# A change to a kernel

A Trainium2 kernel in raw Bass. Each change is traced through the code before it is run; then its result is given, and at the end why.

## The inputs

From the reference program:

~~~python
D_MODEL = 1024
BATCH = 1
SEQ = 512
DEPTH = 2
GRID_W = 64
EPS = 1e-6
Q_BLOCK = 128
ROPE_THETA = 10000.0
NEG_INF = -1e30
N_GROUPS = 4
GROUP_WIDTH = D_MODEL // N_GROUPS
MIX_WIDTH = N_GROUPS * GROUP_WIDTH
D_FF = 256 * ((8 * D_MODEL // 3 + 255) // 256)
NA_HEAD_DIM = 64
NA_HEADS = GROUP_WIDTH // NA_HEAD_DIM
NA_KH = 8
NA_KW = 16
MLA_HEADS = 4
MLA_V = GROUP_WIDTH // MLA_HEADS
MLA_NOPE = 64
MLA_ROPE = 32
MLA_Q_RANK = D_MODEL // 4
MLA_KV_RANK = D_MODEL // 8
DIFF_HEADS = 4
DIFF_V = GROUP_WIDTH // DIFF_HEADS
DIFF_QK = DIFF_V // 2
GQA_HEADS = 4
GQA_KV_HEADS = 2
GQA_DIM = GROUP_WIDTH // GQA_HEADS
T5_BUCKETS = 32
T5_MAX_DIST = 128
A_IN = 3 * NA_HEADS * NA_HEAD_DIM
B_IN = MLA_Q_RANK + MLA_KV_RANK + MLA_ROPE
C_IN = 3 * DIFF_HEADS * DIFF_V
D_IN = (GQA_HEADS + 2 * GQA_KV_HEADS) * GQA_DIM
IN_WIDTH = A_IN + B_IN + C_IN + D_IN
IN_SPLITS = [A_IN, A_IN + B_IN, A_IN + B_IN + C_IN]
DEPTH_2 = 1
D_MIX = D_MODEL
D_GROUP = D_MIX // 4
HEAD_DIM = 64
def setup_inputs(seed=0):
    out = dict(first_inputs(seed))
    for name, value in second_inputs(seed + 1).items():
        if name != "x":
            out[name + "_2"] = value
    return out
def setup_inputs(seed=0):
    import zlib
    import numpy as np
    out = dict(_drawn_inputs(seed))
    spreads = {}
    factors = {'na_q_norm': 2.801,
     'na_k_norm': 3.006,
     'mla_q_lat_norm': 3.06,
     'mla_q_norm': 3.273,
     'mla_k_norm': 2.911,
     'diff_q_norm': 3.804,
     'diff_k_norm': 3.815,
     'gqa_q_norm': 3.039,
     'b_forget_2': 46.28,
     'rwkv_w2_2': 8.0,
     'rwkv_a0_2': 4.501,
     'rwkv_a2_2': 4.441,
     'rwkv_ln_g_2': 5.867,
     'rwkv_ln_b_2': 8.0,
     'lru_conv_b_2': 4.053,
     'lru_b_a_2': 64.0,
     'lru_b_x_2': 50.524}
    for name, (base, spread) in spreads.items():
        noise = np.random.default_rng([zlib.crc32(name.encode()), seed]).standard_normal(out[name].shape)
        drawn = base * np.exp(spread * noise) if base else spread * noise
        out[name] = jnp.asarray(drawn.astype(out[name].dtype))
    for name, factor in factors.items():
        out[name] = (out[name] * factor).astype(out[name].dtype)
    return out
~~~

## The kernel

This version passes the check below. Parts that the changes do not touch are left out, as marked.

~~~python
from contextlib import ExitStack
import numpy as np
import concourse.bass as bass
from concourse import mybir
F32 = mybir.dt.float32
F32R = mybir.dt.float32r
ALU = mybir.AluOpType
ACT = mybir.ActivationFunctionType
AX = mybir.AxisListType
P = 128
D = 1024
S = 512
# ... lines 13 to 18 left out
KD = D // P
KF = F // P
T = S // P
HEADS = 4
HD = G // HEADS
NA_KH, NA_KW = 8, 16
NOPE, ROPE = 64, 32
QKD = NOPE + ROPE
Q_RANK, KV_RANK = D // 4, D // 8
DQK = HD // 2
# ... lines 29 to 38 left out
PW = 256
# ... lines 40 to 42 left out
N_FFN = 2 * N_HALF
IN_BLOCKS = [[(NA_QK, 2 * PW)], [(GQ_QK, 2 * PW)], [(C_Q, B_IN)], [(DF_QK, 2 * PW)], [(NA_V, PW), (DF_V, PW)]]
IN_WIDTH = [sum(w for _, w in pieces) for pieces in IN_BLOCKS]
assert sum(IN_WIDTH) == IN_W and G == PW == Q_RANK and max(IN_WIDTH) == 2 * PW
N_IN = 2 * len(IN_BLOCKS)
N_PROJ = N_IN * T
N_COPY = len(IN_BLOCKS) * T
KB = KD // 2
PAN_IN = N_FFN
PAN_LAT = PAN_IN + N_IN
PAN_OUT = PAN_LAT + 1
PAN_FFN2 = PAN_OUT + D // PW
N_PAN = PAN_FFN2 + N_FFN
assert KH % 2 and KD % 2 == 0
# ... lines 57 to 64 left out
for _name, _n in (("mla_q_norm", QKD), ("mla_k_norm", QKD), ("gqa_q_norm", HD), ("gqa_k_norm", HD),
                  ("diff_lambda", 4 * DQK), ("lambda_init", 1), ("one_less_init", 1)):
    ROWS[_name] = sum(n for _, n in ROWS.values()), _n
N_ROWS = sum(n for _, n in ROWS.values())
SEGS = [(NA_QK, 0, 8, HD), (C_Q, 8, 1, Q_RANK), (C_Q + Q_RANK, 9, 1, KV_RANK), (DF_QK, 10, 16, DQK),
# ... lines 70 to 73 left out
def attention_pairs():
    tiles = range(T)
    na, mla = ([(m, i, (h, h + 1)) for h in (0, 2) for i in tiles] for m in ("na", "mla"))
    gqa = [("gqa", i, (h, h + 2)) for h in (0, 1) for i in tiles]
    diff = [("diff", i, (2 * h, 2 * h + 1)) for h in range(HEADS) for i in tiles]
    pairs = list(na)
    for n in range(2 * T):
        pairs += [diff[n], gqa[n]]
    rest, last = diff[2 * T:], list(mla)
# ... lines 83 to 86 left out
PAIRS = attention_pairs()
N_P = len(PAIRS)
DIFF = [p for p, x in enumerate(PAIRS) if x[0] == "diff"]
MIXERS = ["na", "gqa", "diff", "mla"]
MIX_AT = {"na": 0, "mla": 1, "diff": 2, "gqa": 3}
TILE_END = {m: [max(p for p, x in enumerate(PAIRS) if x[0:2] == (m, i)) for i in range(T)] for m in MIXERS}
FIRST = {m: min(p for p, x in enumerate(PAIRS) if x[0] == m) for m in MIXERS}
RING = 3
TURN_LAG, MIX_LAG = 2, 3
OUT_SPLIT = N_P - 3
GN_ROOT, GN_SCALE, GN_TURN = MIX_LAG + 1, MIX_LAG + 2, MIX_LAG + 4
GROUPS = {"na": SEGS[0:1], "gqa": SEGS[4:5], "lat": SEGS[1:3], "diff": SEGS[3:4]}
# ... lines 99 to 112 stand in the diff
N_TURNED = len(TURNS)
TURN_FREED = {"up": "up", "na": "turn", "lat": "turn", "diff": "turn", "gqa": "turn", "mla": "turn"}
N_TP = sum(TURN_FREED.get(k) == "turn" for k, _, _ in TURNS)
TURNS_BY_STEP = {}
for _n, (_, _, _at) in enumerate(TURNS):
# ... lines 118 to 124 stand in the diff
    return k if rest == 0 and 0 <= k < n else None
def turn_at(kind, j):
    return [x[0:2] for x in TURNS].index((kind, j))
def turns_freed(n):
    kinds = [TURN_FREED.get(k, "y") for k, _, _ in TURNS[0:n + 1]]
    return kinds[n], kinds.count(kinds[n])
def turn_bank(n):
    kind, j, _ = TURNS[n]
    return {"na": j % 2, "lat": j % 2, "diff": j % 2, "y diff": 1 - j, "y mla": 1 - j}.get(kind, 1)
# ... lines 134 to 157 left out
IN2_STEPS = [(n, kind, at, t) for n, (kind, at) in enumerate(IN2_KINDS)
             for t in range({"tok": T, "lora": 1}.get(kind, 2))]
# ... lines 160 to 164 left out
LORA_STEP = next(m for m, x in enumerate(IN2_STEPS) if x[1] == "lora")
def in2_step(kind, at, t=1):
    return next(m for m, x in enumerate(IN2_STEPS) if x[1:] == (kind, at, t))
# ... lines 168 to 199 left out
def at_layer(l, per_layer, n):
    return l * per_layer + n
# ... lines 202 to 207 left out
def build_program(nc, A, out):
    ctx = ExitStack()
    with ctx:
# ... lines 211 to 221 left out
        h_hi = sb("h_hi", [P, KD, S], F32R)
        h_lo_at = place[0]
        h_lo = sb("h_lo", [P, KD, S], F32R)
# ... lines 225 to 262 left out
        total = sb("total", [P, 8])
        share = sb("share", [P, 8])
        ratio = sb("ratio", [P, 1])
        lam = sb("lam", [P, 4])
        junk = sb("junk", [P, G])
        gain_rope = sb("gain_rope", [P, 2, T, 2 * ROPE])
        rope_ms = sb("rope_ms", [P, T])
        proj = wide[:, 0:T * IN_W].rearrange("p (t n) -> p t n", t=T)
        x_tok = wide[:, 0:T * D].rearrange("p (t n) -> p t n", t=T)
        qk_T = work[:, :].rearrange("p (j s) -> p j s", j=KF)
        DF_T, GQ_T, MQ_T, LAT_T, NA_T = 0, 4, 16, 16, 18
        assert LAT_T * S >= 4 * PAN and NA_T + 4 == KF
        def mk_tile(l):
            return 8 + 4 * (slot(l, PAN_OUT) == 0)
        lat_T = [qk_T[:, LAT_T, :], qk_T[:, LAT_T + 1, :], wide[:, T * IN_W:T * IN_W + S]]
        mix_rows = mixed[:, :, :, :].rearrange("p a t n -> p (a t n)").rearrange("p (j s) -> p j s", j=4)
        silu, hid_full = probs, probsT
        x_gain = mix_rows[:, 0:2, :]
        sq_sum, rstd = mix_rows[:, 2, :], mix_rows[:, 3, :]
        sq_row, diag = probs, probsT[:, 0, :]
        sq_next, sq_next_row = rstd, probsT
# ... lines 284 to 292 left out
        assert KEY_ROPE + T * ROPE <= KF * S
# ... lines 294 to 298 left out
        banks = ctx.enter_context(nc.psum_tensor("bank", [P, 8 * S], F32))
        bank = [banks[:, b * S:(b + 1) * S] for b in range(8)]
# ... lines 301 to 310 left out
        def value_half(mixer, h):
            return {"na": h % 2, "diff": h // 2 % 2, "gqa": h // 2, "mla": 1}[mixer] * HD
        def pair_probs(p):
            if p % RING == 2:
                return late_hi if p < FIRST["diff"] else qk_T[:, KF - 2:KF]
# ... lines 316 to 318 left out
        def mix_of(mixer):
            if mixer == "gqa":
                return spare_hi[:, 2:4].rearrange("p a s -> p (a s)").rearrange("p (t n) -> p t n", t=T)
            return mixed[:, mixer == "diff"]
        def mix_gain(mixer, j):
            return col("diff_subln") if mixer == "diff" else col(mixer + "_beta", j)
# ... lines 325 to 365 left out
        y_split = sem("y_split")
        y_free = sem("y_free")
# ... lines 368 to 373 left out
        proj_copied = sem("proj_copied")
# ... lines 375 to 379 left out
        turned = sem("turned")
# ... lines 381 to 389 left out
        probs_ready = sem("probs_ready")
# ... lines 391 to 398 left out
        out_done = sem("out_done")
# ... lines 400 to 543 left out
        def parts(at, k, n, a=0):
            return [w[:, at, a:a + k * n].rearrange("p (k n) -> p k n", k=k) for w in (w_hi, w_lo)]
# ... lines 546 to 549 left out
        def slot(l, i):
            return at_layer(l, N_PAN, i) % 2
# ... lines 552 to 565 left out
        def _(sp):
# ... lines 567 to 572 left out
            def take(l, i, more=0):
                sp.wait_ge(split_ready[slot(l, i)], used(l, i, more) + 1)
# ... lines 575 to 580 left out
            def load_down(l, f, i, half, d, more=0):
                take(l, i, more)
                w = w_down[f][l].rearrange("(k p) n -> p k n", p=P)
                for a, b in ((0, KH // 2), (KH // 2, KH)):
                    sp.dma_start(raw[:, slot(l, i), a * P:b * P].rearrange("p (k n) -> p k n", k=b - a),
                                 w[:, half * KH + a:half * KH + b, bass.ds(d * P, P)]).then_inc(raw_loaded[slot(l, i)], 16)
            def load_columns(l, i, w, pieces, k0=0, kn=KD):
# ... lines 588 to 591 left out
                for a, m in pieces:
                    step = kn // 2 if len(pieces) == 1 else kn
                    for k in range(0, kn, step):
                        sp.dma_start(to[:, k:k + step, o:o + m], k_rows(w, l)[:, k0 + k:k0 + k + step, a:a + m])\
                            .then_inc(raw_loaded[slot(l, i)], 16)
# ... lines 597 to 615 left out
            for l in range(DEPTH):
# ... lines 617 to 621 left out
                sp.dma_start(uq, k_rows(A["mla_w_uq"], l)).then_inc(raw_loaded[slot(l, PAN_LAT)], 16)
                sp.dma_start(ukv, A["mla_w_ukv"][l]).then_inc(raw_loaded[slot(l, PAN_LAT)], 16)
# ... lines 624 to 665 left out
        def _(pe):
# ... lines 667 to 684 left out
            def spread_roots(n, both):
                pe.wait_ge(diag_ready, n + 1)
                for b, d in ((MISC + 1, diag), (MISC, diag_in)) if both else ((MISC + 1, diag),):
                    for t in range(T):
                        cut = slice(t * P, (t + 1) * P)
# ... lines 690 to 705 left out
            def split(l, i, more=0):
                pe.wait_ge(split_ready[slot(l, i)], used(l, i, more) + 2)
            def gate_up(l, i, b, g, more=0, ready=None, between=None):
                split(l, i, more)
                pe.wait_ge(pair_free, g + 1)
                for j in range(2):
                    last = product(bank[2 * b + j][:, :], w_parts(slot(l, i), KD, P, slice(None), j * D), h_parts(), KD,
                                   ready if j == 0 else None)
                    if j == 0 and between is not None:
                        between()
                last.then_inc(gate_up_done, 1)
            def first_gate_up():
# ... lines 718 to 720 left out
                product(bank[0][:, :], w_parts(0, KD, P, slice(None)), h_parts(), KD, 0)
                split(0, 0)
                pe.wait_ge(x_copied_dve, 1)
                product(bank[1][:, :], w_parts(0, KD, P, slice(None), D), h_parts(), KD).then_inc(gate_up_done, 1)
# ... lines 725 to 727 left out
            def down(l, i, b, d, hid_count, more=0):
                split(l, i, more)
                pe.wait_ge(down_added, d + 1)
                product(bank[MIXED + b][:, :], w_parts(slot(l, i), KH, P, slice(None)),
                        [lambda k, x=x: x[:, k, :] for x in (hid_hi, hid_lo)], KH, hid=hid_count).then_inc(down_done, 1)
            def ffn(l, f):
                c = 0 if f == 1 else 2
                for half in range(2):
                    first, g = ffn_first(f, half), hid_at(l, f, half)
                    if half == 0:
# ... lines 738 to 742 left out
                        spread_roots(q, next_ is not None)
# ... lines 744 to 753 left out
            def project(l):
                for n in range(N_IN):
                    i, w, (block, part) = PAN_IN + n, IN_WIDTH[n // 2], divmod(n, 2)
                    for t in range(T):
                        if n == NA_TURN_PANEL + t // 2:
                            turn(l, t)
                        if n == LAT_TURN_PANEL + t // 2:
# ... lines 761 to 766 stand in the diff
                        product(bank[t][:, 0:w], h_parts(slice(t * P, (t + 1) * P), part * KB),
                                w_parts(slot(l, i), KB, w, slice(None)), KB,
                                operand(l, 1) + part * KB if block == 0 and t == 0 else None,
                                begin=(part == 0), end=(part == 1)).then_inc(proj_done, 1)
                        if m == 2:
                            sums_of_squares(norm_at(l, MIX_NORM))
            def turn(l, n):
                kind, t, _ = TURNS[n]
                behind = turn_behind(n)
                if behind is not None:
                    freed, count = turns_freed(behind)
                    pe.wait_ge({"turn": turn_copied, "up": up_copied, "y": y_split}[freed],
                               at_layer(l, {"turn": N_TP, "up": 2 * T, "y": 2 * len(MIXERS)}[freed], count))
                if kind in ("y diff", "y mla") and turn_bank(n) == 0:
                    pe.wait_ge(mix_taken, at_layer(l, N_P, N_P))
                b = bank[MISC + turn_bank(n)]
                if kind == "up":
                    latents_up(l, b, *divmod(t, 2)).then_inc(turned, 1)
                    return
                if kind in GROUPS:
                    order = list(GROUPS).index(kind)
                    pe.wait_ge(prepared, at_layer(l, (len(GROUPS) + 2) * T, order * T + t + 1))
                    a, m = GROUPS[kind][0][0], {"lat": 3, "gqa": 3}.get(kind, 4)
                    parts = [proj[:, t, a + j * P:a + (j + 1) * P] for j in range(m)]
                elif kind == "mla":
                    pe.wait_ge(prepared, at_layer(l, (len(GROUPS) + 2) * T, len(GROUPS) * T + t + 1))
                    a = (MQ_AT, MK_AT)[t % 2]
                    parts = [proj[:, t // 2, a + h * QKD:a + (h + 1) * QKD] for h in range(HEADS)]
                else:
                    mixer = MIXERS.index(kind[2:])
                    pe.wait_ge(gn_scaled, at_layer(l, len(MIXERS), mixer + 1))
                    parts = [mix_of(kind[2:])[:, i, t * P:(t + 1) * P] for i in range(T)]
                for j, part in enumerate(parts):
                    last = pe.transpose(b[0:part.shape[1], j * P:(j + 1) * P], part, ident[:, :])
                last.then_inc(turned, 1)
            def latents_up(l, b, t, j):
                if t == 0 and j == 0:
                    pe.wait_ge(raw_loaded[slot(l, PAN_LAT)], (used(l, PAN_LAT) + 1) * 32)
                    pe.wait_ge(turn_copied, at_layer(l, N_TP, turns_freed(turn_at("diff", T - 1))[1]))
# ... lines 806 to 808 left out
                for k in range(2):
                    last = pe.matmul(b[:, 0:HEADS * QKD], lat_T[k][:, t * P:(t + 1) * P], uq[:, k, :],
                                     start=(k == 0), stop=(k == 1))
                return last
            def operands(l, mixer, h, i):
                cut = slice(i * P, (i + 1) * P)
                if mixer == "na":
                    q, k, b, n = NA_T + h // 2, NA_T + 2 + h // 2, h % 2 * HD, HD
                elif mixer == "diff":
                    q, k, b, n = DF_T + h // 4, DF_T + 2 + h // 4, h % 4 * DQK, DQK
                elif mixer == "gqa":
                    q, k, b, n = GQ_T + h % 2, GQ_T + 2, h // 2 * HD, HD
                else:
                    q, k, b, n = MQ_T + h, mk_tile(l) + h, 0, QKD
                return qk_T[b:b + n, q, cut], qk_T[b:b + n, k, :]
            def values(mixer, h, t):
                a = {"na": NA_V + h // 2 * P, "diff": DF_V + h // 4 * P, "gqa": GQ_V, "mla": KV_AT + h * P}[mixer]
                return proj[:, t, a + value_half(mixer, h):a + value_half(mixer, h) + HD]
            def weigh(to, share, value, begin, end):
                for half in range(2):
# ... lines 829 to 837 stand in the diff
                            pe.wait_ge(probs_ready, at_layer(l, 2 * N_P, 2 * (p - 1)))
                        if p == FIRST[mixer]:
                            last = turn_at(mixer, 2 * T - 1 if mixer == "mla" else T - 1)
                            pe.wait_ge(turn_copied, at_layer(l, N_TP, turns_freed(last)[1]))
                        for j, h in enumerate(heads):
                            q, k = operands(l, mixer, h, i)
                            pe.matmul(bank[SCORE + 2 * (p % 2) + j], q, k, start=True, stop=True).then_inc(scores_done, 1)
                    p = step - TURN_LAG
                    if 0 <= p < N_P:
                        single = PAIRS[p][0] == "diff"
                        if single:
                            pe.wait_ge(pair_ready, at_layer(l, len(DIFF), DIFF.index(p) + 1))
                        else:
                            pe.wait_ge(probs_ready, at_layer(l, 2 * N_P, 2 * (p + 1)))
                        if p:
                            pe.wait_ge(probsT_ready, at_layer(l, N_P, p))
# ... lines 854 to 859 left out
                    if 0 <= p < N_P:
                        pe.wait_ge(probsT_ready, at_layer(l, N_P, p + 1))
                        if p:
                            pe.wait_ge(mix_taken, at_layer(l, N_P, p))
                        else:
                            pe.wait_ge(turn_copied, at_layer(l, N_TP, turns_freed(turn_at("diff", T - 1))[1]))
                        mixer, i, heads = PAIRS[p]
                        for j in (1,) if mixer == "diff" else (0, 1):
                            for t in range(T):
                                o = j * P + value_half(mixer, heads[j])
                                last = weigh(bank[PAIR_MIXED][:, o:o + HD], pair_probsT(p)[:, j, t * P:(t + 1) * P],
                                             values(mixer, heads[j], t), t == 0, t == T - 1)
# ... lines 872 to 905 stand in the diff
                    if d % 2 == 0:
                        split(l, PAN_OUT + d // 2)
                    pe.wait_ge(out_added, at_layer(l, KD, d - 3))
                    products(d, range(KD), True, True)
            def out2_product(d, ks, terms, begin=False, end=False):
                i = slot(DEPTH, PAN2_OUT + d * P // PW)
                hi, lo = parts(i, KD, PW)
                cut = slice(d % 2 * P, (d % 2 + 1) * P)
                for k in ks:
                    for w, h in [((hi, h_hi), (hi, h_lo), (lo, h_hi))[n] for n in terms]:
                        last = pe.matmul(out2_bank(d), w[:, k, cut], h[:, k, :], start=begin and k == ks[0] and h is h_hi and w is hi,
                                         stop=end and k == ks[-1] and w is lo)
                return last
            for l in range(DEPTH):
# ... lines 920 to 926 stand in the diff
                    if t == 0:
                        split(DEPTH, n)
                    if m == PE_BESIDE["gates"][0]:
                        pe.wait_ge(small_loaded, 16 * 10)
                    if m >= 4:
                        if m - 4 in IN2_TOK:
                            pe.wait_ge(in2_tok, IN2_TOK.index(m - 4) + 1)
                        else:
                            pe.wait_ge(in2_feat, IN2_FEAT.index(m - 4) + 1)
                    ready = OPERAND_2 if m == 0 else None
                    if kind == "tok":
                        last = product(bank[m % 4][:, 0:G], h_parts(slice(t * P, (t + 1) * P)),
                                       w_parts(slot(DEPTH, n), KD, G, slice(None)), KD, ready)
                    else:
                        last = product(bank[m % 4][:, :], w_parts(slot(DEPTH, n), KD, P if kind == "lora" else G,
                                                                  slice(t * P, (t + 1) * P)), h_parts(), KD, ready)
# ... lines 943 to 948 left out
            def turn_tokens(n, parts, b):
                for j, part in enumerate(parts):
                    last = pe.transpose(bank[b][:, j * P:(j + 1) * P], part, ident[:, :])
                last.then_inc(turn2, 1)
            def lru_gate_products(ct):
# ... lines 954 to 957 left out
                for g, name in enumerate(("w_a", "w_x")):
                    for par in range(2):
                        rows_ = slice(par * HD, (par + 1) * HD)
# ... lines 961 to 963 left out
            def rwkv_rates(ct):
# ... lines 965 to 969 left out
                cut = slice(ct * P, (ct + 1) * P)
                for g in range(2):
                    rows_ = slice(g * RW_LORA, (g + 1) * RW_LORA)
                    last = pe.matmul(bank[MISC + g][:, :], small("lora_w")[rows_, cut], rw_lora[rows_, :],
# ... lines 974 to 1009 left out
            def fox():
                pe.wait_ge(in2_tok, len(IN2_TOK))
                pe.wait_ge(in2_feat, len(IN2_FEAT))
                for step in range(N_FOX + 3):
                    u = step
                    if u < N_FOX:
                        pair, i = FOX_UNITS[u]
                        n, cut = (i + 1) * P, slice(i * P, (i + 1) * P)
# ... lines 1018 to 1050 left out
            def stick():
                for step in range(N_STICK + 2):
# ... lines 1053 to 1093 left out
                    if step in (1, 2):
                        j = step - 1
                        pe.wait_ge(gated, 1)
                        if j:
                            pe.wait_ge(y_split, at_layer(DEPTH, 2 * len(MIXERS), 1))
# ... lines 1099 to 1101 left out
            def rwkv_turn(m):
                t, second = divmod(m, 2)
                cut = slice(t * P, (t + 1) * P)
# ... lines 1105 to 1110 left out
            def rwkv_pairs(e, right, b):
                for ci in range(2):
                    for pair in range(2):
                        for half in range(2):
                            t0 = (2 * e + ci) * P + half * HD
                            cut, rows_ = slice(t0, t0 + HD), slice(half * HD, (half + 1) * HD)
# ... lines 1117 to 1251 left out
            early, late = [0, 1, 2, 3, 6, 7], [4, 5]
            pe.wait_ge(lru_done, 2)
            pe.wait_ge(y_split, at_layer(DEPTH, 2 * len(MIXERS), 4))
            pe.wait_ge(hi_ready[slot(DEPTH, PAN2_OUT)], used(DEPTH, PAN2_OUT) + 1)
# ... lines 1256 to 1263 left out
            pe.wait_ge(y_split, at_layer(DEPTH, 2 * len(MIXERS), 6))
# ... lines 1265 to 1274 left out
            def turn_out(half):
                pe.wait_ge(y_scaled, (half + 1) * KD // 2)
                for t in range(T):
# ... lines 1278 to 1280 left out
                    if half and b in OUT_BANKS[0]:
                        pe.wait_ge(y_copied[0], OUT_BANKS[0].index(b) + 1)
# ... lines 1283 to 1289 left out
        def _(act):
            def split(l, i, n, more=0):
                at = slot(l, i)
                act.wait_ge(raw_loaded[at], (used(l, i, more) + 1) * 32)
                act.copy(w_hi[:, at, 0:n], raw[:, at, 0:n]).then_inc(hi_ready[at], 1)
# ... lines 1295 to 1303 left out
            def first_part(first, k, x):
                act.wait_ge(gain_ready, first + k + 1)
                act.copy(h_hi[:, k, :], x).then_inc(h_hi_ready, 1)
# ... lines 1307 to 1313 left out
            def norm_root(n, next_=None):
                act.preload_act_table_set("natural_log_exp_and_others")
                act.wait_ge(mean_ready, n + 1)
                inverse_root((rstd_tok if next_ is None else rstd_x)[:, :], mean_sq[:, :]).then_inc(rstd_ready, 1)
# ... lines 1318 to 1323 left out
            def hid_part(g, b, at):
                act.wait_ge(hid_whole, g + 1)
                act.copy(hid_hi_flat[:, at], hid_full[:, b, :]).then_inc(hid_hi_ready, 1)
# ... lines 1327 to 1332 left out
            def ffn(l, f):
                for half in range(2):
# ... lines 1335 to 1338 left out
                    def tile(j, i, next_):
                        at = bass.ds(i * (2 * S) + j * S, S) if i is not None else slice(j * S, (j + 1) * S)
                        turn_ = 0 if i is None else i * 2
                        more = 0 if i is None else i
# ... lines 1343 to 1375 left out
            def project(l):
                norm_root(norm_at(l, MIX_NORM))
                act.drain()
                for n in range(N_IN):
                    block, part = divmod(n, 2)
                    for t in range(T):
                        if n == NA_TURN_PANEL + t // 2:
                            turn_copy(l, t)
                        if n == LAT_TURN_PANEL + t // 2:
                            turn_copy(l, T + t)
                    for g in GROUPS:
# ... lines 1387 to 1392 stand in the diff
                            last = act.activation(proj[:, t, a:a + w], bank[t][:, o:o + w], ACT.Copy, scale=rstd_tok[:, t:t + 1])
                            o += w
                        last.then_inc(proj_copied, 1)
                    if n + 2 < N_IN:
                        act.wait_ge(proj_done, at_layer(l, N_PROJ, (n + 1) * T))
                        split(l, PAN_IN + n + 2, KB * IN_WIDTH[(n + 2) // 2])
                    for g in GROUPS:
                        if n == GROUP_PANEL[g]:
                            squares(l, g)
            def out_splits(l, first, done, count, after, finish):
                for c in range(2, D // PW + (2 if after is None else 1)):
                    if c < D // PW or after is not None:
                        act.wait_ge(done, count + (c - 1) * (PW // P))
                        split(l, first + c if c < D // PW else after + c - D // PW, PAN)
                    for j in range(PW // P):
                        finish((c - 2) * (PW // P) + j)
            def ffn2_operand(l):
                for k in range(KD):
                    if k < KD - 1:
                        act.wait_ge(y_free, at_layer(l, KD - 1, k + 1))
                    else:
                        act.wait_ge(out_done, at_layer(l, KD, KD))
# ... lines 1415 to 1419 left out
            def squares(l, g):
                order = list(GROUPS).index(g)
# ... lines 1422 to 1427 left out
            def seg_roots(l, g):
                order = list(GROUPS).index(g)
                act.wait_ge(seg_mean, at_layer(l, len(GROUPS), order + 1))
                inverse_root(group_of(seg_rs, g), group_of(seg_ms, g)).then_inc(seg_root, 1)
            def turn_copy(l, n):
                kind, t, _ = TURNS[n]
                act.wait_ge(turned, at_layer(l, N_TURNED, n + 1))
                whole = bank[MISC + turn_bank(n)]
                if kind == "up":
                    t, j = divmod(t, 2)
                    a, w = ((MQ_AT, HEADS * QKD), (KV_AT, HEADS * P))[j]
                    act.copy(proj[:, t, a:a + w], whole[:, 0:w])
                    if t >= 2:
                        act.wait_ge(lat_summed, at_layer(l, T, t - 1))
                    x, to = whole[:, 0:w], lat_squares(t, j)
                    if j:
                        x = x.rearrange("p (h n) -> p h n", h=HEADS)[:, :, 0:NOPE]
                        to = to.rearrange("p (h n) -> p h n", h=HEADS)
                    act.activation(to, x, ACT.Square).then_inc(up_copied, 1)
                    return
                b = whole[:, :].rearrange("p (j s) -> p j s", j=4)
                cut = slice(t * P, (t + 1) * P)
                if kind == "lat":
                    for j in range(2):
                        act.activation(lat_T[j][:, cut], b[:, j, :], ACT.Copy, scale=col("mla_q_lat_norm", j))
                    last = act.activation(lat_T[2][:, cut], b[:, 2, :], ACT.Copy, scale=col("mla_kv_lat_norm"))
                elif kind == "gqa":
                    last = act.copy(qk_T[:, GQ_T:GQ_T + 3, cut], b[:, 0:3, :])
                elif kind == "mla":
                    o = mk_tile(l) if t % 2 else MQ_T
                    last = act.activation(qk_T[0:QKD, o:o + HEADS, t // 2 * P:(t // 2 + 1) * P], b[0:QKD], ACT.Copy,
                                          scale=col(("mla_q_col", "mla_k_col")[t % 2])[0:QKD])
                else:
                    o = NA_T if kind == "na" else DF_T
                    act.activation(qk_T[:, o:o + 2, cut], b[:, 0:2, :], ACT.Copy, scale=col(kind + "_q_norm"))
                    last = act.activation(qk_T[:, o + 2:o + 4, cut], b[:, 2:4, :], ACT.Copy, scale=col(kind + "_k_norm"))
                last.then_inc(turn_copied, 1)
            def attention(l):
                act.wait_ge(lam_dots, at_layer(l, 1, 1))
                act.activation(lam[:, 0:2], lam[:, 0:2], ACT.Exp).then_inc(lam_exps, 1)
                for step in range(N_STEPS + 3):
                    for n in TURNS_BY_STEP.get(step - 1, []):
                        if TURNS[n][0] in TURN_FREED:
                            turn_copy(l, n)
# ... lines 1472 to 1474 left out
                    if 0 <= p < N_P:
                        act.wait_ge(probs_turned, at_layer(l, N_P, p + 1))
                        if p >= 2:
                            act.wait_ge(mix_done, at_layer(l, N_P, p - 1))
                        if PAIRS[p][0] == "diff":
                            last = act.copy(pair_probsT(p)[:, 1, :], bank[PAIR_TURNED + 1])
                        else:
                            last = act.copy(pair_probsT(p), two_banks(PAIR_TURNED))
                        last.then_inc(probsT_ready, 1)
                    p = step
                    if p < N_P:
                        turned_score = -1.0 if PAIRS[p][0] in ("na", "diff") else 1.0
                        for j in range(2):
                            act.wait_ge(max_ready, at_layer(l, 2 * N_P, 2 * p + j + 1))
                            act.activation(pair_probs(p)[:, j, :], bank[SCORE + 2 * (p % 2) + j], ACT.Exp,
                                           bias=top[:, p % 2, j:j + 1], scale=turned_score,
                                           accum_out=total[:, 2 * (p % 4) + j:2 * (p % 4) + j + 1]).then_inc(probs_ready, 1)
                    if step == UP + 2 * T:
                        act.nop().then_inc(hi_ready[slot(l, PAN_LAT)], 1)
                    if step == ML_ROOT:
                        act.wait_ge(lat_mean, at_layer(l, 1, 1))
                        inverse_root(lat_rs[:, :, :], lat_ms[:, :, :]).then_inc(lat_root, 1)
                    for n, mixer in enumerate(MIXERS):
                        if step == TILE_END[mixer][-1] + GN_ROOT:
                            act.wait_ge(gn_mean, at_layer(l, len(MIXERS), n + 1))
                            heads = slice(0, HEADS if mixer == "diff" else 1)
                            inverse_root(mix_rs[:, n % 2, :, heads], mix_ms[:, n % 2, :, heads]).then_inc(gn_root, 1)
                    if step == OUT_SPLIT:
                        split(l, PAN_OUT, PAN)
                    if step == N_STEPS:
                        act.wait_ge(scores_done, at_layer(l, 2 * N_P, 2 * N_P))
                        split(l, PAN_OUT + 1, PAN)
            def y_first_part(l, n):
                mixer, j = TURNS[n][0][2:], TURNS[n][1]
                act.wait_ge(turned, at_layer(l, N_TURNED, n + 1))
                act.activation(h_hi[:, 2 * MIX_AT[mixer] + j, :], bank[MISC + turn_bank(n)], ACT.Copy,
# ... lines 1511 to 1514 left out
            def first_hi(k):
                act.wait_ge(x_turned, k + 1)
                act.activation(h_hi[:, k, :], bank[k][:, :], ACT.Copy, scale=first_gain[:, k:k + 1]).then_inc(h_hi_ready, 1)
            def first_copy(k):
                act.wait_ge(h_ready, k + 1)
                act.copy(xT[:, k, :], bank[k][:, :]).then_inc(x_copied_act, 1)
# ... lines 1521 to 1525 left out
            act.copy(w_hi[:, 0, 0:D], raw[:, 0, 0:D]).then_inc(first_gate_hi, 1)
# ... lines 1527 to 1531 left out
            act.copy(w_hi[:, 0, D:PAN], raw[:, 0, D:PAN]).then_inc(hi_ready[0], 1)
# ... lines 1533 to 1554 left out
            def project2():
                norm_root(norm_at(DEPTH - 1, NEXT_NORM), DEPTH - 1)
                act.wait_ge(diag_ready, spread_at(DEPTH - 1, NEXT_NORM) + 1)
                for m, (n, kind, at, t) in enumerate(IN2_STEPS):
# ... lines 1559 to 1567 left out
                    if kind == "feat" and at == SG_T and t == 1:
                        act.wait_ge(in2_feat, IN2_FEAT.index(m) + 1)
# ... lines 1570 to 1601 left out
            def lru_first_parts():
                for ct in range(2):
                    act.wait_ge(lru_done, ct + 1)
                    act.copy(h_hi[:, 6 + ct, :], lru_y[:, ct, :]).then_inc(lru_hi, 1)
# ... lines 1606 to 1638 left out
            def fox():
                for step in range(N_FOX + 3):
                    u = step - 2
                    if 0 <= u < N_FOX:
# ... lines 1643 to 1646 left out
                        act.copy(fox_pT[u % 2][:, :, 0:n], two_banks(4)[:, :, 0:n]).then_inc(fox_T, 1)
# ... lines 1648 to 1659 left out
                    if 0 <= m < 2 * T:
# ... lines 1661 to 1664 left out
                        act.copy(y[:, t, :], bank[7][:, G:2 * G]).then_inc(turn2_copied, 1)
            def stick():
                for step in range(N_STICK + 2):
# ... lines 1668 to 1684 left out
                    if step in (1, 2):
                        act.wait_ge(turn2, TURN2_FOX + step)
                        act.copy(h_hi[:, step - 1, :], bank[7][:, :]).then_inc(y_hi_ready, 1)
            def stick_first_parts():
                for pair in range(2):
                    act.wait_ge(sb_taken, pair + 1)
                    act.copy(h_hi[:, 2 + pair, :], sb_gated[:, pair, :]).then_inc(y_hi_ready, 1)
            def out_first_parts():
                for j in range(2):
                    act.wait_ge(turn2, TURN2_OUT + j + 1)
                    act.copy(h_hi[:, 4 + j, :], bank[MISC + j][:, :]).then_inc(y_hi_ready, 1)
# ... lines 1696 to 1708 left out
            def rwkv():
                for e in range(2):
                    act.wait_ge(fromv_done, e + 1)
                    act.copy(from_v[:, e, :], bank[MISC + e][:, :]).then_inc(fromv_ready, 1)
                for v in range(1, LEVELS):
                    for e in range(2):
                        act.wait_ge(level_u[e], v + 1)
                        act.copy(level_U[:, e, :], bank[LEVEL_U[e]][:, :]).then_inc(level_u_ready[e], 1)
# ... lines 1717 to 1744 left out
        def _(dve):
# ... lines 1746 to 1753 left out
            def split(l, i, n, more=0):
                at = slot(l, i)
                dve.wait_ge(hi_ready[at], used(l, i, more) + 1)
                dve.tensor_tensor(w_lo[:, at, 0:n], raw[:, at, 0:n], w_hi[:, at, 0:n].bitcast(F32), ALU.subtract)\
                    .then_inc(split_ready[at], 1)
# ... lines 1759 to 1761 left out
            def second_part(first, k, x):
                dve.wait_ge(h_hi_ready, first + k + 1)
                dve.tensor_tensor(h_lo[:, k, :], x, h_hi[:, k, :].bitcast(F32), ALU.subtract).then_inc(h_ready, 1)
# ... lines 1765 to 2005 left out
            def mla_key_rope(l):
                dve.wait_ge(proj_copied, at_layer(l, N_COPY, N_COPY))
# ... lines 2008 to 2045 left out
            def prepare(l, step):
# ... lines 2047 to 2054 left out
                if step == UP + 2 * T + 1:
                    dve.wait_ge(hi_ready[slot(l, PAN_LAT)], used(l, PAN_LAT) + 1)
                    dve.nop().then_inc(split_ready[slot(l, PAN_LAT)], 1)
# ... lines 2058 to 2065 left out
            def subtract_maps(l, p):
                a = 2 * (p % 4)
                dve.wait_ge(probs_ready, at_layer(l, 2 * N_P, 2 * (p + 1)))
# ... lines 2069 to 2076 left out
            def maxima(l, p):
                mixer, i, heads = PAIRS[p]
                if mixer in ("gqa", "mla"):
                    dve.wait_ge(scores_done, at_layer(l, 2 * N_P, 2 * (p + 1)))
# ... lines 2081 to 2083 left out
                for j, h in enumerate(heads):
                    dve.wait_ge(scores_done, at_layer(l, 2 * N_P, 2 * p + j + 1))
# ... lines 2086 to 2088 left out
            def take_mixed(l, p):
# ... lines 2090 to 2093 left out
                if mixer == "diff":
                    h, half = heads[0] // 2, value_half(mixer, heads[0])
                    dve.wait_ge(mix_done, at_layer(l, N_P, p + 1))
# ... lines 2097 to 2101 left out
                dve.wait_ge(mix_done, at_layer(l, N_P, p + 1))
# ... lines 2103 to 2110 left out
            def mix_sums(n, mixer, i):
# ... lines 2112 to 2119 left out
                if i == T - 1:
                    dve.drain()
                    parts = HEADS if mixer == "diff" else 1
                    mean_square(ms[:, :, 0:parts], G // parts).then_inc(gn_mean, 1)
# ... lines 2124 to 2129 left out
            def y_second_part(l, n):
                mixer, j = TURNS[n][0][2:], TURNS[n][1]
                k = 2 * MIX_AT[mixer] + j
                dve.wait_ge(y_hi_ready, at_layer(l, 2 * len(MIXERS), 2 * MIXERS.index(mixer) + j + 1))
                dve.scalar_tensor_tensor(h_lo[:, k, :], bank[MISC + turn_bank(n)], mix_gain(mixer, j),
                                         h_hi[:, k, :].bitcast(F32), ALU.mult, ALU.subtract).then_inc(y_split, 1)
            def attention(l):
                dve.wait_ge(bias_ready, at_layer(l, 1, 1))
                for step in range(N_STEPS + 3):
# ... lines 2139 to 2158 left out
                    for n, mixer in enumerate(MIXERS):
# ... lines 2160 to 2166 left out
                        if i == 0:
                            dve.wait_ge(gn_root, at_layer(l, len(MIXERS), n + 1))
# ... lines 2169 to 2176 left out
            def mix_out(l):
                def add(d):
                    dve.wait_ge(out_done, at_layer(l, KD, d + 1))
                    dve.tensor_tensor(xT[:, d, :], xT[:, d, :], bank[d % 4][:, :], ALU.add).then_inc(out_added, 1)
                    dve.drain()
                    gained(operand(l, 2), d, x_gains[:, d, :], col("ffn2_norm", d))
                def part(k):
                    second_part(operand(l, 2), k, x_gains[:, k, :])
                n = norm_at(l, FFN2_NORM)
                for d in range(KD - 1):
                    add(d)
                    if d in (1, 3):
                        split(l, PAN_OUT + 2 + d // 2, PAN)
                        add_square(n, d - 1)
                        add_square(n, d)
                    if d == 5:
                        split(l, PAN_FFN2, PAN)
                    if d in (4, 5):
                        add_square(n, d)
                for k in range(KD - 2):
                    part(k)
                add(KD - 1)
                part(KD - 2)
                add_square(n, KD - 2)
                part(KD - 1)
                add_square(n, KD - 1)
                split(l, PAN_FFN2 + 1, PAN)
                dve.drain()
                dve.nop().then_inc(x_ready, 1)
# ... lines 2206 to 2281 left out
            def turned_part(j, k, b):
                n = {0: 0, 4: 4}[k] + j
                dve.wait_ge(y_hi_ready, at_layer(DEPTH, 2 * len(MIXERS), n + 1))
                dve.tensor_tensor(h_lo[:, k + j, :], bank[b][:, :], h_hi[:, k + j, :].bitcast(F32), ALU.subtract)\
                    .then_inc(y_split, 1)
            def stick_second_part(pair):
                dve.wait_ge(y_hi_ready, at_layer(DEPTH, 2 * len(MIXERS), 2 + pair + 1))
                dve.tensor_tensor(h_lo[:, 2 + pair, :], sb_gated[:, pair, :], h_hi[:, 2 + pair, :].bitcast(F32), ALU.subtract)\
                    .then_inc(y_split, 1)
# ... lines 2291 to 2601 left out
def small_tables():
# ... lines 2603 to 2607 left out
    parts = {"levels": np.concatenate(levels, 1), "strict_T": s < t, "incl_T": s <= t, "eye": s == t,
# ... lines 2609 to 2684 left out
~~~

## The check

Each version is built for the chip and then run in the instruction-level simulator with its race detector on. The run must end, and the outputs must be finite and agree with the reference within bounds. A version can fail by a data race, a semaphore race, a deadlock, NaN or inf, wrong values, a read of memory that it has not written, or a refusal by the build. The simulator fills memory that was never written with NaN and refuses most reads of bytes that still belong to an earlier tile.

## Change 1, to the kernel above

~~~diff
--- before.py
+++ after.py
@@ -99,14 +99,16 @@
 GROUP_PANEL = {"na": 1, "gqa": 3, "lat": 5, "diff": 7}
 NA_TURN_PANEL = GROUP_PANEL["na"] + 4
 LAT_TURN_PANEL = GROUP_PANEL["lat"] + 3
+DIFF_TURN_PANEL = GROUP_PANEL["diff"] + 2
+assert DIFF_TURN_PANEL == N_IN - 1
 GQ_TURN = 2
 UP = GQ_TURN + T
 ML_SUM = UP + 2
 ML_ROOT = ML_SUM + 2 * T
-ML_SCALE = ML_ROOT
+ML_SCALE = ML_ROOT + 1
 ML_TURN = ML_SCALE + 1
 TURNS = ([("na", t, None) for t in range(T)] + [("lat", t, None) for t in range(T)] +
-         [("diff", t, t // 2) for t in range(T)] + [("gqa", t, GQ_TURN + t) for t in range(T)] +
+         [("diff", t, None) for t in range(T)] + [("gqa", t, GQ_TURN + t) for t in range(T)] +
          [("up", m, UP + m) for m in range(2 * T)] + [("mla", m, ML_TURN + m) for m in range(2 * T)] +
          [("y " + m, j, TILE_END[m][-1] + GN_TURN + j) for m in MIXERS for j in range(2)])
 TURNS.sort(key=lambda x: -1 if x[2] is None else x[2])
@@ -118,7 +120,7 @@
     TURNS_BY_STEP.setdefault(_at, []).append(_n)
 N_STEPS = TILE_END["mla"][-1] + GN_TURN
 assert GQ_TURN + T <= FIRST["gqa"] and ML_TURN + 2 * T <= FIRST["mla"] and FIRST["diff"] > 2
-assert all(len(x) == (2 if TURNS[x[0]][0] == "diff" else 1) for at, x in TURNS_BY_STEP.items() if at is not None)
+assert all(len(x) == 1 for at, x in TURNS_BY_STEP.items() if at is not None)
 assert TILE_END["na"][-1] + GN_TURN + 1 < FIRST["mla"] + MIX_LAG
 def nth(step, first, every, n):
     k, rest = divmod(step - first, every)
@@ -761,6 +763,9 @@
                             turn(l, T + t)
                     split(l, i)
                     for t in range(T):
+                        if n == DIFF_TURN_PANEL and t in (1, 3):
+                            turn(l, 2 * T + t - 1)
+                            turn(l, 2 * T + t)
                         m = n * T + t
                         if part == 0 and block:
                             pe.wait_ge(proj_copied, at_layer(l, N_COPY, (block - 1) * T + t + 1))
@@ -829,9 +834,33 @@
                     last = pe.matmul(to[half * HD:(half + 1) * HD], share[:, half * HD:(half + 1) * HD], value, start=begin, stop=end)
                 return last
             def attention(l):
-                pe.wait_ge(proj_copied, at_layer(l, N_COPY, N_COPY))
+                early = [2 * MIX_AT[m] + j for m in MIXERS[:-1] for j in range(2)]
+                late = [2 * MIX_AT[MIXERS[-1]] + j for j in range(2)]
+                def products(d, ks, begin, end):
+                    hi, lo = parts(slot(l, PAN_OUT + d * P // PW), KD, PW)
+                    cut = slice(d * P % PW, d * P % PW + P)
+                    for k in ks:
+                        if d < 4:
+                            y = MIXERS.index(next(m for m in MIXERS if MIX_AT[m] == k // 2))
+                            pe.wait_ge(y_split, at_layer(l, 2 * len(MIXERS), 2 * y + k % 2 + 1))
+                        for w, h in ((hi, h_hi), (hi, h_lo), (lo, h_hi)):
+                            last = pe.matmul(bank[d % 4], w[:, k, cut], h[:, k, :], start=(begin and k == ks[0] and w is hi and h is h_hi),
+                                             stop=(end and k == ks[-1] and w is lo))
+                        if d == KD - 1 and k < KD - 1:
+                            last.then_inc(y_free, 1)
+                    if end:
+                        last.then_inc(out_done, 1)
                 for step in range(N_STEPS):
                     p = step
+                    if p < 2:
+                        pe.wait_ge(proj_copied, at_layer(l, N_COPY, N_COPY - 2 * (1 - p)))
+                    if p == N_P + 1:
+                        pe.wait_ge(probs_ready, at_layer(l, 2 * N_P, 2 * (N_P - 1)))
+                        split(l, PAN_OUT)
+                        products(0, early[0:4], True, False)
+                    if p == N_P + 2:
+                        pe.wait_ge(probs_ready, at_layer(l, 2 * N_P, 2 * N_P))
+                        products(1, early[0:4], True, False)
                     if p < N_P:
                         mixer, i, heads = PAIRS[p]
                         if p >= 2:
@@ -872,34 +901,16 @@
                         last.then_inc(mix_done, 1)
                     for n in TURNS_BY_STEP.get(step, []):
                         turn(l, n)
-            def mix_out(l):
-                early = [2 * MIX_AT[m] + j for m in MIXERS[:-1] for j in range(2)]
-                late = [2 * MIX_AT[MIXERS[-1]] + j for j in range(2)]
-                def products(d, ks, begin, end):
-                    hi, lo = parts(slot(l, PAN_OUT + d * P // PW), KD, PW)
-                    cut = slice(d * P % PW, d * P % PW + P)
-                    for k in ks:
-                        if d < 4:
-                            y = MIXERS.index(next(m for m in MIXERS if MIX_AT[m] == k // 2))
-                            pe.wait_ge(y_split, at_layer(l, 2 * len(MIXERS), 2 * y + k % 2 + 1))
-                        for w, h in ((hi, h_hi), (hi, h_lo), (lo, h_hi)):
-                            last = pe.matmul(bank[d % 4], w[:, k, cut], h[:, k, :], start=(begin and k == ks[0] and w is hi and h is h_hi),
-                                             stop=(end and k == ks[-1] and w is lo))
-                        if d == KD - 1 and k < KD - 1:
-                            last.then_inc(y_free, 1)
-                    if end:
-                        last.then_inc(out_done, 1)
-                pe.wait_ge(probs_ready, at_layer(l, 2 * N_P, 2 * N_P))
-                split(l, PAN_OUT)
                 for d in range(2):
-                    products(d, early, True, False)
+                    products(d, early[4:], False, False)
+                split(l, PAN_OUT + 1)
+                products(2, early, True, False)
                 for n in TURNS_BY_STEP[N_STEPS] + TURNS_BY_STEP[N_STEPS + 1]:
                     turn(l, n)
-                split(l, PAN_OUT + 1)
-                products(2, early, True, False)
+                products(3, early[0:3], True, False)
                 for d in range(2):
                     products(d, late, False, True)
-                products(3, early, True, False)
+                products(3, early[3:], False, False)
                 for d in range(2, 4):
                     products(d, late, False, True)
                 for d in range(4, KD):
@@ -920,7 +931,6 @@
                 ffn(l, 1)
                 project(l)
                 attention(l)
-                mix_out(l)
                 ffn(l, 2)
             def project2():
                 for m, (n, kind, at, t) in enumerate(IN2_STEPS):
@@ -1387,6 +1397,9 @@
                         if n == GROUP_PANEL[g] + 1:
                             seg_roots(l, g)
                     for t in range(T) if part else ():
+                        if n == DIFF_TURN_PANEL and t in (1, 3):
+                            turn_copy(l, 2 * T + t - 1)
+                            turn_copy(l, 2 * T + t)
                         act.wait_ge(proj_done, at_layer(l, N_PROJ, n * T + t + 1))
                         o = 0
                         for a, w in IN_BLOCKS[block]:
~~~

### Trace

1. Hunks, in order.
   - Constants: `DIFF_TURN_PANEL = 9`, with an assert. `ML_SCALE` moves one step later. The `diff` turns lose their attention steps.
   - The step assert now demands one turn per step.
   - PE `project`: inside panel 9, turns 8 and 9 come before t=1, and turns 10 and 11 before t=3. They use banks MISC and MISC+1 and `turned`.
   - PE `attention`: the output products move inside. The `proj_copied` wait is split over steps 0 and 1. Products 0 and 1 begin at steps N_P+1 and N_P+2 in banks 0 and 1.
   - The tail of `mix_out` becomes the tail of `attention`. Product 3 is cut into [0:3] and [3:]. The call to `mix_out` goes.
   - ACT `project`: matching `turn_copy` calls in panel 9, which write `qk_T` tiles 0..3 and increment `turned`/`turn_copied`.

2. Constants. `GROUP_PANEL["diff"]` is 7, so the new value is 9. `N_IN` is 2*5 = 10, so the assert holds. The stable sort puts all None entries first: na 0..3, lat 4..7, diff 8..11. `turn(l, 2*T + t - 1)` at t=1 names 8 and then 9, and at t=3 names 10 and 11. Indices agree on PE and ACT, so `turned` and `turn_copied` keep their numbering.

3. Could the split `proj_copied` wait let a score overwrite an unread projection bank? Step 0 waits for N_COPY-2, meaning t=0 and t=1 of panel 9 are copied, and writes banks 0 and 1. Step 1 waits for N_COPY and writes banks 2 and 3. The banks match; closed. The value rows are first read at p=0's mix, later than step 1.

4. Do PE and ACT block each other in panel 9? PE issues product t=0, turns 8 and 9, products t=1 and t=2, turns 10 and 11, then product t=3. ACT copies t=0, copies turns 8 and 9, copies t=1 and t=2, copies turns 10 and 11, then copies t=3. Turn 8 reuses the bank of lat 2, whose copy comes at the top of panel 9. Turn 10 reuses turn 8's bank, copied at t=1. No cycle appears between these two. Turn 8 also waits `prepared` = 3*4+1 from DVE, and the DVE lines that give it are left out. ACT does `seg_roots` for diff in panel 8, so its input exists by then.

5. Early output products. N_P is 8+8+16+8 = 40. Step 41 waits `probs_ready` for 78 in the layer: pair 38, banks 0 and 1, has been read by ACT, and DVE's maxima precede its exponentials. Product 0 begins in bank 0. Step 42 waits for all 80 and begins bank 1. Each group starts once with k=0 and continues with `begin=False`. Its bank has no other group meanwhile, so the written bits survive.

6. Does `products` at step 41 wait on something PE has yet to issue? `early` is [0,1,6,7,4,5], and early[0:4] is na and gqa. The y turns of na come before the first mla mix by an assert. gqa pairs finish within the first 24 pairs, so their turns at TILE_END+7 come well before 41. The ACT split of `PAN_OUT` is at step 37. Closed.

7. Tail. Banks 0 and 1 add k=4,5, bank 2 takes all of `early`, then the mla turns, then bank 3 takes [6's predecessors] 0,1,6, the late parts of 0 and 1, and 7,4,5 for bank 3. Every k appears once for each d: 0,1,6 and 7,4,5 plus late 2,3. `out_done` comes in order 0,1,2,3. The sums are whole.

8. Now what the early ACT copies overwrite. `turn_copy` for diff writes `qk_T[:, o:o + 2, cut]` and `o+2:o+4` with o = `DF_T` = 0, thus `work` tiles 0..3, columns t*128 on. Are those bytes free in panel 9? The code says `assert LAT_T * S >= 4 * PAN`. With PAN = 8*256 = 2048 this is 8192 >= 8192. So tiles 0..15 of `work` coincide with four panels of weights, and only tiles from 16 may be written while projection weights live. LAT_T = 16 and NA_T = 18 are exactly the tiles written during `project`.

9. Which weights? `mk_tile(l)` is 8 when `PAN_OUT` is in slot 1 and 12 when in slot 0. The mla keys therefore dodge the slot of a panel split at step 37. That makes tiles 8..11 slot 0 and tiles 12..15 slot 1 of one split array, and tiles 0..3 and 4..7 slots 0 and 1 of the other: `w_hi` and `w_lo` with [P, 2, PAN]. Could tiles 0..7 be `raw` instead? Output weights must be loaded to `raw` ahead of the split, and lat weights occupy a `raw_loaded` slot while diff operands live, so that reading fits poorly. The allocation lines themselves are left out.

10. Slots by layer. `slot(l, i)` = (l*N_PAN + i) % 2. `PAN_IN` = 2*N_HALF is even, and N_PAN = 2*N_FFN + 15 is odd. Layer 0, panel 9: odd, slot 1, tiles 4..7 and 12..15. The diff copies hit slot 0, holding panel 8, whose products ended before the `proj_done` of panel 9, t=0, which ACT has met. Layer 0 is clean.

11. Layer 1, panel 9: N_PAN + PAN_IN + 9 is even, slot 0. Its width is 512 and KB = 4, so it fills 4*512 = 2048 columns, precisely tiles 0..3. ACT, after `proj_done` for t=0 and `turned` for 8, writes tiles 0..3 at columns 0:128, then 128:256. PE has by then issued turn 9 and goes on to product t=1, reading `w_parts(slot(l, i), KB, w, ...)` from the same slot. Is there a wait between them? For block 4, part 1 the condition `part == 0 and block` is false, and PE waits on none of ACT's diff copies before products t=1 and t=2. Turn 10 waits on ACT only to protect its bank. The engines are independent and only semaphores order them, as the Trainium skill's architecture overview states.

12. In the earlier code the diff copies stood in ACT's `attention`, and PE's diff turns followed the full projection, so every weight read had ended. The move removes that order and adds no slot-dependent tile for `DF_T`. Values would be damaged too, since t=2 and t=3 would multiply by diff operands, but the unordered access comes first.

13. Weighing: banks, counts, turn order and split sums close. The layer 1 write of tiles 0..3 against PE's reads of slot 0 is unordered on every schedule, given the layout drawn from the two printed lines. The unseen DVE order for `prepared` leaves a smaller chance of a hang. The forecast is a data race.

Verdict before the run: it fails with a data race (chance of passing: 17 in 100).

### Result

The version failed with a data race.

~~~text
RaceCondition: Single-core race (core 0)
WRITE(work_56) without proper synchronization with prior op READ(w_hi_57) which is PE instruction #6955, but this WRITE is only synchronized with PE instructions through #6948.
Prior Instruction I-5091 :  PE Matmult out=[dt.float32@bank_set+512:[[4096, 128], [1, 512]]] in=[dt.float32r@w_hi_57_set:[[4096, 128], [1, 512]], dt.float32r@h_lo_51_set+2176:[[4096, 128], [1, 128]]] start_tensor_calc=False stop_tensor_calc=False tile_size=(128, 128) tile_position=(0, 0) 
Current Instruction I-11073 : ACT Activation wait:S[turned]>=49 out=[dt.float32@work_56_set:[[11264, 128], [512, 2], [1, 128]]] in=[dt.float32@bank_set+3072:[[4096, 128], [1, 256]], 0, dt.float32@cols_70_set+29:[[40, 128], [1, 1]], 0] func=ActivationFunctionType.Copy 
~~~

## Trying a fix

Step 11 found this. `turned` >= 49 is layer 1's turn 8 (40 + 9), writing `work_56` from offset 0; PE #6955 reads `w_hi_57` for t=1 (`h_lo` offset 2176 = 4*512 + 128). Diff copies need all of panel 9's `proj_done`; turns 10 and 11 must therefore follow its products.

~~~diff
--- before.py
+++ after.py
@@ -764,7 +764,7 @@
                     split(l, i)
                     for t in range(T):
-                        if n == DIFF_TURN_PANEL and t in (1, 3):
-                            turn(l, 2 * T + t - 1)
-                            turn(l, 2 * T + t)
+                        if n == DIFF_TURN_PANEL and t == 1:
+                            turn(l, 2 * T)
+                            turn(l, 2 * T + 1)
                         m = n * T + t
                         if part == 0 and block:
@@ -776,4 +776,6 @@
                         if m == 2:
                             sums_of_squares(norm_at(l, MIX_NORM))
+                for t in (2, 3):
+                    turn(l, 2 * T + t)
             def turn(l, n):
                 kind, t, _ = TURNS[n]
@@ -1398,7 +1400,8 @@
                             seg_roots(l, g)
                     for t in range(T) if part else ():
-                        if n == DIFF_TURN_PANEL and t in (1, 3):
-                            turn_copy(l, 2 * T + t - 1)
-                            turn_copy(l, 2 * T + t)
+                        if n == DIFF_TURN_PANEL and t == 2:
+                            act.wait_ge(proj_done, at_layer(l, N_PROJ, N_PROJ))
+                            turn_copy(l, 2 * T)
+                            turn_copy(l, 2 * T + 1)
                         act.wait_ge(proj_done, at_layer(l, N_PROJ, n * T + t + 1))
                         o = 0
@@ -1413,4 +1416,6 @@
                         if n == GROUP_PANEL[g]:
                             squares(l, g)
+                for t in (2, 3):
+                    turn_copy(l, 2 * T + t)
             def out_splits(l, first, done, count, after, finish):
                 for c in range(2, D // PW + (2 if after is None else 1)):
~~~

ACT writes tiles 0..3 only after `proj_done` counts panel 9's last product, so every weight read has ended. PE's products t=1..3 wait on no copy; turn 10 then waits for copy 8, which needs no later PE work, so no cycle arises. Turn order and `proj_copied` order stay, and copies 8 and 9 still precede those of t=2 and t=3. A fault later in layer 1 could still have been hidden. Chance of passing: 86 in 100.

The patched version passed the check.

The pass shows that the race is gone and that the run ends; the patched version was not run on a chip. The patch cures the fault but over-orders: "Diff copies need all of panel 9's `proj_done`" holds for layer 1 only. Given up in layer 0 without need are copies 8 and 9 beside products 1 and 2, and turns 10 and 11 with their copies inside panel 9. A destination chosen by layer, as `mk_tile(l)` is, might mend it instead, if `GQ_T` is kept clear of it.

The try's "wait on no copy" is true of the diff copies only: turns 8 and 9 stand before product t=1 and reuse the banks of lat 2 and 3, whose copies ACT makes at the top of panel 9. The argument that no cycle arises also rests on lines left out, namely the body of `turn_behind` and the DVE lines that give `prepared`.

## Why change 1 failed

Engines order only by semaphores, as the Trainium skill's architecture overview has it, and ACT's wait for a turn counts none of the products that PE issues after that turn. Before the change the copies stood in `attention`: PE issued the diff turns after the whole projection, so `turned` covered every weight read. A chip could overwrite weights still to be read, so its results could be wrong too.

The trace in hindsight. The forecast was right, by the real cause. Step 11 decided it, resting on step 8's reading of the `LAT_T * S >= 4 * PAN` assert and on step 10's slot parity. Steps 8 and 9 rested on left-out allocation lines; the message confirms the overlap with `w_hi` slot 0.

One detail of step 1 is false, without effect on the verdict: ACT's `turn_copy` does not increment `turned`. It waits on `turned`, which PE's `turn` increments, and itself increments `turn_copied`. Step 8's "only tiles from 16 may be written while projection weights live" is too strong: as step 10 says, the diff copies of layer 0 hit a slot whose reads have ended, and the failing run reached layer 1 without a report against them.

Step 4's doubt about `prepared` is settled in the simulator for turns 8 and 9, which the patched version keeps in panel 9; turns 10 and 11 now follow the products. The moved output products and the split `proj_copied` wait also stand there and pass. Damaged values (step 12) were not observed, since the race ended the run. Step 12's "would" is too strong for t=2, whose product nothing orders against copies 8 and 9.

To carry over. When a copy is moved earlier into a phase that still reads double-buffered weights, work out for every layer which slot is live then and whether the copy's destination shares its bytes; an odd panel count per layer swaps the slots.
